# A change to a kernel

A Trainium2 kernel in Tile. Each change is traced through the code before it is run; then its result is given, and at the end why.

## The inputs

From the reference program:

~~~python
D_MODEL = 1024
BATCH = 1
SEQ = 256
DEPTH = 1
HEAD_DIM = 64
MOBA_HEADS = 8
MOBA_BLOCK = 256
MOBA_TOPK = 3
MOBA_Q_CHUNK = 8
DSA_HEADS = 8
DSA_TOPK = 256
DSA_Q_CHUNK = 16
IDX_HEADS = 8
IDX_DIM = 64
MEM_LEN = 256
X_HEADS = 4
X_HEAD_DIM = 128
ROPE_THETA = 10000.0
RMS_EPS = 1e-6
N_BRANCH = 3
MOBA_W = MOBA_HEADS * HEAD_DIM
DSA_W = DSA_HEADS * HEAD_DIM
X_W = X_HEADS * X_HEAD_DIM
IN_SIZES = (MOBA_W, MOBA_W, MOBA_W, MOBA_W, DSA_W, DSA_W, DSA_W, DSA_W,
            IDX_HEADS * IDX_DIM, IDX_DIM, IDX_HEADS, X_W, X_W, N_BRANCH * D_MODEL)
IN_WIDTH = 4 * MOBA_W + 4 * DSA_W + IDX_HEADS * IDX_DIM + IDX_DIM + IDX_HEADS + 2 * X_W + N_BRANCH * D_MODEL
kernel_name = 'hybrid_moba_dsa_xattn_gated_block'
NEG_INF = -jnp.inf
_drawn_inputs = setup_inputs
def setup_inputs(seed: int = 0) -> dict:
    key = jax.random.key(seed)
    ks = jax.random.split(key, 12)
    f32 = jnp.float32
    nrm = lambda k, shape, s: jax.random.normal(k, shape, f32) * s
    return {
        'x': nrm(ks[0], (BATCH, SEQ, D_MODEL), 1.0),
        'mem': nrm(ks[1], (BATCH, MEM_LEN, D_MODEL), 1.0),
        'g_in': 1.0 + nrm(ks[2], (DEPTH, D_MODEL), 0.02),
        'w_in': nrm(ks[3], (DEPTH, D_MODEL, IN_WIDTH), D_MODEL ** -0.5),
        'b_merge': nrm(ks[4], (DEPTH, N_BRANCH * D_MODEL), 0.1),
        'g_mem': 1.0 + nrm(ks[5], (DEPTH, D_MODEL), 0.02),
        'w_mem_kv': nrm(ks[6], (DEPTH, D_MODEL, 2 * X_W), D_MODEL ** -0.5),
        'w_up_moba': nrm(ks[7], (DEPTH, MOBA_W, D_MODEL), MOBA_W ** -0.5),
        'w_up_dsa': nrm(ks[8], (DEPTH, DSA_W, D_MODEL), DSA_W ** -0.5),
        'w_up_cross': nrm(ks[9], (DEPTH, X_W, D_MODEL), X_W ** -0.5),
        'w_out': nrm(ks[10], (DEPTH, D_MODEL, D_MODEL), D_MODEL ** -0.5),
        'g_final': 1.0 + nrm(ks[11], (D_MODEL,), 0.02),
    }
def setup_inputs(seed=0):
    import zlib
    import numpy as np
    out = dict(_drawn_inputs(seed))
    spreads = {}
    factors = {'g_in': 5.924, 'b_merge': 8.0, 'g_mem': 8.0, 'g_final': 2.828}
    for name, (base, spread) in spreads.items():
        noise = np.random.default_rng([zlib.crc32(name.encode()), seed]).standard_normal(out[name].shape)
        drawn = base * np.exp(spread * noise) if base else spread * noise
        out[name] = __import__('jax').numpy.asarray(drawn.astype(out[name].dtype))
    for name, factor in factors.items():
        out[name] = (out[name] * factor).astype(out[name].dtype)
    return out
~~~

## The kernel

This version passes the check below.

~~~python
from collections import defaultdict
from contextlib import ExitStack
import concourse.bass as bass
import concourse.tile as tile
from concourse import mybir
from concourse._compat import with_exitstack
F32 = mybir.dt.float32
F32R = mybir.dt.float32r
AF = mybir.ActivationFunctionType
OP = mybir.AluOpType
AX = mybir.AxisListType
P = 128
S = 256
D = 1024
NK = D // P
NH = 8
HD = 64
XH = 4
TOPK = 64
EPS = 1e-6
NEG = -1e30
TAKEN = -3e38
IN_BLOCKS = [
    ("i0", [(4096, 256), (4672, 8)]),
    ("i1", [(4352, 256), (4608, 64)]),
    ("mq", [(0, 512)]),
    ("mk0", [(512, 256)]),
    ("mk1", [(768, 256)]),
    ("mv", [(1024, 512)]),
    ("dq0", [(2048, 256)]),
    ("dq1", [(2304, 256)]),
    ("dk0", [(2560, 256)]),
    ("dk1", [(2816, 256)]),
    ("dv", [(3072, 512)]),
    ("xq0", [(4680, 256)]),
    ("xq1", [(4936, 256)]),
    ("mg0", [(1536, 256)]),
    ("mg1", [(1792, 256)]),
    ("dg0", [(3584, 256)]),
    ("dg1", [(3840, 256)]),
    ("xg0", [(5192, 256)]),
    ("xg1", [(5448, 256)]),
] + [(f"l{b}{c}", [(5704 + 1024 * b + 256 * c, 256)]) for b in range(3) for c in range(4)]
IN_BLOCKS = [
    (name + suffix, part)
    for name, parts in IN_BLOCKS
    for suffix, part in (
        (("", [(parts[0][0], P)]), ("+", [(parts[0][0] + P, P)]))
        if sum(c for _, c in parts) == 2 * P else (("", parts),)
    )
]
SPLIT_AHEAD = 3
LOAD_AHEAD = 6
WRAW = 4
WARM = 9
HALVED = 2
ORDER = (
    "mk0", "mk1", "i0", "dq0", "xq0", "i1", "dq1", "dk0", "dk1", "xk0", "xq1", "dv", "xk1",
    "xv", "mg0", "mg1", "dg0", "dg1", "xg0", "xg1", "l10", "l01", "l00", "u00", "l02", "u10",
    "l20", "l03", "u01", "u02", "u20", "l21", "u03", "l11", "u11", "l23", "u21", "l12", "l13",
    "l22", "u12", "u13", "u23", "u22",
)
LOAD_ROWS = 1
X_STATS = 6
IDX = (27.5, 30, 35)
TURNS = (('mq', 8.5, 15.5), ('mk', 13.5, 20.5), ('dq', 28, 33), ('dk', 33, 36))
M_PAIRS = ((23, 25.5), (24, 27.5), (26.5, 29.5), (29.5, 31.5))
D_PAIRS = ((43.5, 47.5), (46.5, 49.5), (51.5, 53.5), (54.5, 55.5))
X_HEADS = (41.5, 44.5, 49, 50.5)
GATES = 59.5
MEM = (1.5, 6, 11, 15, 21.5)
def block_places(blocks, nk):
    places, at = {}, 0
    for name, parts in blocks:
        n = sum(c for _, c in parts)
        places[name] = (at, n)
        at += P * nk * n
    return places
class Steps:
    def __init__(self):
        self.steps = []
        self.side = defaultdict(list)
        self.first = {}
        self.end = {}
    def add(self, load, mm):
        self.steps.append((load, mm))
    def at(self, step, fn, *args):
        self.side[step].append((fn, args))
@with_exitstack
def hybrid_layer_kernel(
    ctx: ExitStack,
    tc: tile.TileContext,
    x: bass.AP,
    xT: bass.AP,
    memT: bass.AP,
    x0g: bass.AP,
    w_in: bass.AP,
    w_kv: bass.AP,
    w_up: bass.AP,
    w_out: bass.AP,
    g_final: bass.AP,
    consts: bass.AP,
    out: bass.AP,
):
    nc = tc.nc
    const = ctx.enter_context(tc.tile_pool(name="const", bufs=1))
    raws = ctx.enter_context(tc.tile_pool(name="raws", bufs=4))
    ws = ctx.enter_context(tc.tile_pool(name="ws", bufs=SPLIT_AHEAD + 2))
    work = ctx.enter_context(tc.tile_pool(name="work", bufs=2))
    keep = ctx.enter_context(tc.tile_pool(name="keep", bufs=1))
    psum = ctx.enter_context(tc.tile_pool(name="psum", bufs=1, space=bass.MemoryType.PSUM))
    ctx.enter_context(tc.manual_schedule(engines={mybir.EngineType.PE, mybir.EngineType.Pool}))
    in_places = block_places(IN_BLOCKS, NK)
    plan = Steps()
    at = plan.at
    def k4(nm, dt=F32):
        return keep.tile([P, 4, S], dt, name=nm, tag="t4", bufs=6)
    cst = const.tile([P, 512], F32, name="cst")
    x_first = const.tile([P, S + 2 * NK + 24], F32, name="x_first")
    ones = const.tile([P, P], F32, name="ones")
    eps_t = const.tile([P, 1], F32, name="eps_t")
    tab = const.tile([P, 2, P], F32, name="tab")
    tabT = const.tile([P, 2, S], F32, name="tabT")
    bias_c = const.tile([P, 3 * P], F32, name="bias_c")
    iw = const.tile([P, 2, NH], F32, name="iw")
    rB = const.tile([P, S], F32, name="rB")
    mB = const.tile([P, S], F32, name="mB")
    xs_rstd = const.tile([P, 2], F32, name="xs_rstd")
    ident_r = const.tile([P, P], F32R, name="ident_r")
    x_rstd = const.tile([P, 2], F32, name="x_rstd")
    m_rstd = const.tile([P, 2], F32, name="m_rstd")
    tab0 = cst[:, 0:256].rearrange("p (t c) -> p t c", t=2)
    ident = cst[:, 256:384]
    causal = cst[:, 384:512]
    acts = {}
    def load_act(src_t, gcol, nm, pair, queue=nc.sync):
        if pair == 0:
            acts[nm, "raw"] = raws.tile([P, NK, S], F32, name=f"{nm}T", tag="xr", bufs=1)
            acts[nm] = [
                keep.tile([P, NK, S], F32R, name=f"{nm}{p}", tag=f"{nm}{p}") for p in ("hi", "lo")
            ]
        hi, lo = acts[nm]
        raw = acts[nm, "raw"][:, 2 * pair : 2 * pair + 2, :]
        if nm == "x" and pair == 0:
            nc.sync.dma_start(x_first, x0g)
            load_weights(0, 0)
            nc.sync.dma_start(raw[:, 1, :], src_t[:, 1, :])
            load_weights(0, 1)
        else:
            queue.dma_start(raw, src_t[:, 2 * pair : 2 * pair + 2, :])
        return lambda: split_act(raw, hi, lo, gcol, pair, nm)
    def split_act(raw, hi, lo, gcol, pair, nm):
        for j in range(2):
            k = 2 * pair + j
            g = x_first[:, S + gcol + k : S + gcol + k + 1]
            src = x_first[:, 0:S] if nm == "x" and k == 0 else raw[:, j, :]
            nc.scalar.activation(hi[:, k, :], src, AF.Copy, scale=g)
            nc.vector.scalar_tensor_tensor(
                lo[:, k, :], src, g, hi[:, k, :].bitcast(F32),
                op0=OP.mult, op1=OP.subtract,
            )
        if nm == "e":
            square_sum(raw, nm, pair)
    def square_sum(raw, nm, pair):
        sq = work.tile([P, 2, S], F32, name=f"{nm}sq{pair}", tag=("nat" if pair == 0 else "gate"),
                       bufs=3)
        nc.scalar.activation(sq, raw, AF.Square)
        if pair == 0:
            acts[nm, "sq"] = sq
        else:
            nc.vector.tensor_tensor(acts[nm, "sq"], acts[nm, "sq"], sq, op=OP.add)
    def row_sums(nm):
        ps = psum.tile([P, 512], F32, name=f"{nm}ss", tag="tp", bufs=1)
        for t in range(2):
            for j in range(2):
                nc.tensor.matmul(
                    ps[:, t : t + 1], acts[nm, "sq"][:, j, t * P : (t + 1) * P], ones[:, 0:1],
                    start=j == 0, stop=j == 1,
                )
        return ps[:, 0:2]
    def rsqrt(r, ss, nm):
        v, sd, e = (work.tile([P, 2], F32, name=f"{nm}n{i}", tag=f"n{i}") for i in range(3))
        nc.vector.tensor_scalar(v, ss, 1.0 / D, EPS, op0=OP.mult, op1=OP.add)
        nc.scalar.activation(sd, v, AF.Sqrt)
        nc.vector.reciprocal(r, sd)
        nc.vector.tensor_tensor(e, r, r, op=OP.mult)
        nc.vector.tensor_tensor(e, e, v, op=OP.mult)
        nc.vector.tensor_scalar(e, e, -0.5, 1.5, op0=OP.mult, op1=OP.add)
        nc.vector.tensor_tensor(r, r, e, op=OP.mult)
    loaded, halves = {}, {}
    last_hi = [None]
    def load_weights(s, j=None, queue=nc.sync):
        src, off, nk_all, n, k0, nk = plan.steps[s][0]
        if not j:
            loaded[s] = raws.tile([P, nk, n], F32, name=f"w{s}r", tag="wraw", bufs=WRAW)
        a, b = (0, nk) if j is None else (j, j + 1)
        v = bass.AP(
            tensor=src.tensor, offset=src.offset + off + (k0 + a) * n,
            ap=[[nk_all * n, P], [1, (b - a) * n]],
        )
        queue.dma_start(loaded[s][:, a:b, :].rearrange("p k n -> p (k n)"), v)
    def split_weights(s):
        raw = loaded.pop(s)
        shape = list(raw.shape)
        hi = ws.tile(shape, F32R, name=f"w{s}h", tag="whi")
        lo = ws.tile(shape, F32R, name=f"w{s}l", tag="wlo")
        part = 1 if s < HALVED else shape[1]
        for j in range(0, shape[1], part):
            ks = slice(j, j + part)
            last_hi[0] = nc.scalar.copy(hi[:, ks, :], raw[:, ks, :]).ins
            nc.vector.tensor_sub(lo[:, ks, :], raw[:, ks, :], hi[:, ks, :].bitcast(F32))
        halves[s] = (hi, lo)
    def product(ps, a, b, first, last):
        (ah, al), (bh, bl) = a, b
        nc.tensor.matmul(ps, ah, bh, start=first, stop=False)
        nc.tensor.matmul(ps, ah, bl, start=False, stop=False)
        nc.tensor.matmul(ps, al, bh, start=False, stop=last)
    accs = {}
    def acc_bank(nm):
        tag, bufs = {"mq1": ("sc", 2), "mk0": ("y", 1)}.get(nm[0:3], ("mm", 4))
        return psum.tile([P, 512], F32, name=f"{nm}ps", tag=tag, bufs=bufs)
    def acc_tiles(nm):
        accs[nm] = [acc_bank(f"{nm}_{t}") for t in range(2)]
    def gemm(nm, act, src, place, nk=NK):
        off, n = place
        plan.first[nm] = len(plan.steps)
        for k0 in range(0, nk, 2):
            def mm(w, half, k0=k0):
                if k0 + half == 0:
                    acc_tiles(nm)
                a = act()
                for kk in (half,):
                    k = k0 + kk
                    for t in range(2):
                        tok = slice(t * P, (t + 1) * P)
                        product(
                            accs[nm][t][:, :n], (a[0](k, tok), a[1](k, tok)),
                            (w[0][:, kk, :], w[1][:, kk, :]), k == 0, k == nk - 1,
                        )
            plan.add((src, off, nk, n, k0, 2), mm)
        plan.end[nm] = len(plan.steps)
    def products_t(ps, w, act, ks, nk, cols):
        a = act()
        for kk, k in enumerate(ks):
            product(
                ps, (w[0][:, kk, cols], w[1][:, kk, cols]),
                (a[0](k, slice(0, S)), a[1](k, slice(0, S))), k == 0, k == nk - 1,
            )
    def gemm_t(nm, act, src, off):
        plan.first[nm] = len(plan.steps)
        for f in range(2):
            def mm(w, half, f=f):
                if f + half == 0:
                    accs[nm] = acc_bank(nm).rearrange("p (f s) -> p f s", f=2)
                products_t(
                    accs[nm][:, f, :], [p[:, 4 * half : 4 * half + 4, :] for p in w],
                    act, range(4 * half, 4 * half + 4), NK, slice(0, P),
                )
            plan.add((src, off + f * P * NK * P, NK, P, 0, NK), mm)
        plan.end[nm] = len(plan.steps)
    def gemm_u(nm, act, src, off):
        plan.first[nm] = len(plan.steps)
        def mm(w, half):
            if half == 0:
                accs[nm] = acc_bank(nm).rearrange("p (f s) -> p f s", f=2)
            products_t(accs[nm][:, half, :], w, act, range(4), 4, slice(half * P, half * P + P))
        plan.add((src, off, 4, 2 * P, 0, 4), mm)
        plan.end[nm] = len(plan.steps)
    def gemm_kv(nm, off):
        for k0 in range(0, NK, 4):
            def mm(w, half, k0=k0):
                if k0 + half == 0:
                    accs[nm] = [acc_bank(f"{nm}_{f}")[:, 0:S] for f in range(2)]
                for f in range(2):
                    products_t(
                        accs[nm][f], [p[:, 2 * half : 2 * half + 2, :] for p in w], act_m,
                        range(k0 + 2 * half, k0 + 2 * half + 2), NK, slice(f * P, f * P + P),
                    )
            plan.add((w_kv, off, NK, 2 * P, k0, 4), mm)
        plan.end[nm] = len(plan.steps)
    def gemm_k(nm, act, src, place):
        off, n = place
        for k0 in range(0, NK, 2):
            def mm(w, half, k0=k0):
                if k0 + half == 0:
                    for hf in range(2):
                        accs[f"{nm}{hf}"] = [acc_bank(f"{nm}{hf}_{f}")[:, 0:S] for f in range(2)]
                for f in range(4):
                    products_t(
                        accs[f"{nm}{f // 2}"][f % 2], [p[:, half : half + 1, :] for p in w],
                        act, (k0 + half,), NK, slice(f * P, f * P + P),
                    )
            plan.add((src, off, NK, n, k0, 2), mm)
    def blocks_of(pair):
        return [lambda k, c, p=p: p[:, k, c] for p in pair]
    def act_x():
        return blocks_of(acts["x"])
    def act_m():
        return blocks_of(acts["e"])
    gated_y, u_split = {}, {}
    gemm("mv", act_x, w_in, in_places["mv"])
    gemm_k("mq", act_x, w_in, in_places["mq"])
    plan.steps = [plan.steps[4 * b + r] for r in range(4) for b in range(2)]
    plan.end.update({"mv": 7, "mq": 8, "mq0": 8, "mq1": 8})
    for nm in ORDER:
        if nm in ("i0", "i1", "dv"):
            gemm(nm, act_x, w_in, in_places[nm])
        elif nm == "xv":
            gemm(nm, act_m, w_kv, (P * NK * 512, 512))
        elif nm[0:2] == "xk":
            gemm_kv(nm, P * NK * 256 * int(nm[2]))
        elif nm[0] == "u":
            b, c = int(nm[1]), int(nm[2])
            gemm_u(nm, lambda b=b: blocks_of(gated_y[b]), w_up, (4 * b + c) * P * 4 * 256)
        else:
            gemm_t(nm, act_x, w_in, in_places[nm][0])
    end = plan.end
    def rope(z, nh, t, r, nm):
        w = nh * HD
        t1 = work.tile([P, 512], F32, name=f"{nm}t1", tag="t1")
        t2 = work.tile([P, 512], F32, name=f"{nm}t2", tag="t2")
        c = tab[:, t, 0:HD].unsqueeze(1).to_broadcast([P, nh, HD])
        s = tab[:, t, HD : 2 * HD].rearrange("p (a d) -> p a d", a=2)
        s = s.unsqueeze(1).to_broadcast([P, nh, 2, HD // 2])
        z3 = z.rearrange("p (h d) -> p h d", h=nh)
        sw = bass.AP(
            tensor=z.tensor, offset=z.offset + HD // 2,
            ap=[list(z.ap[0]), [HD, nh], [-(HD // 2), 2], [1, HD // 2]],
        )
        nc.vector.tensor_tensor(t1[:, :w].rearrange("p (h d) -> p h d", h=nh), z3, c, op=OP.mult)
        nc.vector.tensor_tensor(
            t2[:, :w].rearrange("p (h a d) -> p h a d", h=nh, a=2), sw, s, op=OP.mult
        )
        nc.vector.tensor_tensor(r, t1[:, :w], t2[:, :w], op=OP.add)
    def nat_tile(nm):
        return work.tile([P, 512], F32, name=nm, tag="nat", bufs=3)
    idx = {}
    def idx_evac0():
        for t in range(2):
            idx["nat", t] = nat_tile(f"iq{t}")
            z = accs["i0"][t]
            rope(z[:, 0:256], 4, t, idx["nat", t][:, 0:256], f"i0{t}")
            nc.vector.tensor_scalar(
                iw[:, t, :], z[:, 256:264], x_rstd[:, t : t + 1], float(NH**-0.5),
                op0=OP.mult, op1=OP.mult,
            )
    def idx_evac1():
        for t in range(2):
            z = accs["i1"][t]
            rope(z[:, 0:256], 4, t, idx["nat", t][:, 256:512], f"i1{t}")
            ik = work.tile([P, HD], F32, name=f"ik{t}", tag="ik")
            rope(z[:, 256:320], 1, t, ik, f"ik{t}")
            qs = idx["qs", t] = k4(f"iqs{t}", F32R).rearrange("p a b -> p (a b)").rearrange(
                "p (h d) -> p h d", h=NH
            )
            ks = work.tile([P, 2, P], F32R, name=f"iks{t}", tag="iks")
            q3 = idx["nat", t].rearrange("p (h d) -> p h d", h=NH)
            nc.scalar.copy(qs[:, :, 0:HD], q3)
            nc.vector.tensor_sub(qs[:, :, HD:P], q3, qs[:, :, 0:HD].bitcast(F32))
            nc.scalar.copy(ks[:, 0, 0:HD], ik)
            nc.vector.tensor_sub(ks[:, 0, HD:P], ik, ks[:, 0, 0:HD].bitcast(F32))
            nc.gpsimd.tensor_copy(ks[:, 1, 0:HD], ks[:, 0, HD:P])
            nc.gpsimd.tensor_copy(ks[:, 1, HD:P], ks[:, 0, 0:HD])
            idx["ks", t] = ks
    def idx_transpose(t):
        if t == 0:
            idx["q"] = [k4(f"iqT{j}", F32R) for j in range(2)]
            idx["k"] = keep.tile([P, 2, S], F32R, name="ikT", tag="ikT")
            for nm in ("sel", "acc", "wk"):
                idx[nm] = keep.tile([P, 3 * P], F32, name=nm, tag=nm)
        tok = slice(t * P, (t + 1) * P)
        for j in range(2):
            tp = psum.tile([P, 4, P], F32R, name=f"iqt{t}{j}", tag="sc", bufs=2)
            for g in range(4):
                nc.tensor.transpose(tp[:, g, :], idx["qs", t][:, 4 * j + g, :], ident_r)
            nc.scalar.copy(idx["q"][j][:, :, tok], tp)
        tp = psum.tile([P, 2, S], F32R, name=f"ikt{t}", tag="sc", bufs=2)
        for j in range(2):
            nc.tensor.transpose(tp[:, j, 0:P], idx["ks", t][:, j, :], ident_r)
        nc.vector.tensor_copy(idx["k"][:, :, tok], tp[:, :, 0:P])
    PARTS = ((0, slice(0, P)), (1, slice(P, 3 * P)))
    def scores(tiles, nm, b):
        q, k = ([big[nm + x, p] for p in range(2)] for x in "qk")
        for q0, c, n in ((0, 0, P), (P, P, S)):
            for i, (qp, kp) in enumerate(((0, 0), (0, 1), (1, 0))):
                for e in range(2):
                    own = slice(HD * e, HD * e + HD)
                    nc.tensor.matmul(
                        tiles[e][:, c : c + n], q[qp][own, b, q0 : q0 + P], k[kp][own, b, 0:n],
                        start=i == 0, stop=i == 2,
                    )
    def idx_head(g):
        lg = psum.tile([P, 512], F32, name=f"lg{g}", tag="sc", bufs=2)
        q = idx["q"][g // 4][:, g % 4, :]
        for q0, q1, c, n in ((0, P, 0, P), (P, S, P, S)):
            for j in range(2):
                nc.tensor.matmul(
                    lg[:, c : c + n], q[:, q0:q1], idx["k"][:, j, 0:n], start=j == 0, stop=j == 1
                )
        rl = work.tile([P, 3 * P], F32, name=f"rl{g}", tag="ms")
        nc.scalar.activation(rl, lg[:, : 3 * P], AF.Relu, scale=HD**-0.5)
        acc = idx["acc"]
        for t, c in PARTS:
            nc.vector.scalar_tensor_tensor(
                acc[:, c], rl[:, c], iw[:, t, g : g + 1], (bias_c if g == 0 else acc)[:, c],
                op0=OP.mult, op1=OP.add,
            )
    def idx_round(r):
        src, wk = idx["acc" if r == 0 else "wk"], idx["wk"]
        m8 = [work.tile([P, 8], F32, name=f"m8_{r}{t}", tag="m8", bufs=4) for t in range(2)]
        for t, c in PARTS:
            nc.vector.max(m8[t], src[:, c])
        for t, c in PARTS:
            nc.vector.match_replace(
                out=wk[:, c], in_to_replace=m8[t], in_values=src[:, c], imm_value=TAKEN
            )
    def idx_select():
        sel = idx["sel"]
        nc.vector.tensor_scalar(sel, idx["wk"], TAKEN / 2, NEG, op0=OP.is_gt, op1=OP.mult)
        nc.vector.tensor_add(sel, sel, bias_c)
    big = {}
    def qk_evac(nm, hf):
        if hf == 0:
            big[nm] = k4(f"{nm}T")
        dst, z = big[nm][:, 2 * hf : 2 * hf + 2, :], accs[f"{nm}{hf}"]
        if nm == "mq":
            for f in range(2):
                nc.scalar.copy(dst[:, f, :], z[f])
        else:
            nc.scalar.copy(dst, z)
    def qk_swap(nm):
        sw = work.tile([P, 4, S], F32, name=f"{nm}sw", tag="sw", bufs=1)
        for p in range(0, P, 32):
            nc.sync.dma_start(sw[p : p + 32], big[nm][p ^ 32 : (p ^ 32) + 32])
        big[nm, "sw"] = sw
    def qk_rope(nm):
        q, sw = big[nm], big.pop((nm, "sw"))
        cos, sin = (tabT[:, j, :].unsqueeze(1).to_broadcast([P, 4, S]) for j in range(2))
        nc.vector.tensor_tensor(q, q, cos, op=OP.mult)
        nc.vector.tensor_tensor(sw, sw, sin, op=OP.mult)
        nc.vector.tensor_tensor(q, q, sw, op=OP.add)
    def qk_halves(nm):
        hi, lo = (
            keep.tile([P, 4, S], F32R, name=f"{nm}{p}", tag=f"{nm[1]}{p}") for p in ("hi", "lo")
        )
        nc.scalar.copy(hi, big[nm])
        nc.vector.tensor_sub(lo, big[nm], hi.bitcast(F32))
        big[nm, 0], big[nm, 1] = hi, lo
    def pair_rows(r):
        return r.unsqueeze(1).to_broadcast([P, 2, S])
    def xk_evac(hf):
        if hf == 0:
            big["xk"] = (k4("xkh", F32R), k4("xkl", F32R))
        kh, kl = (p[:, 2 * hf : 2 * hf + 2, :] for p in big["xk"])
        sk = work.tile([P, 2, S], F32, name=f"xk{hf}", tag="nat", bufs=3)
        for f in range(2):
            nc.vector.tensor_tensor(sk[:, f, :], accs[f"xk{hf}"][f], mB, op=OP.mult)
        nc.scalar.copy(kh, sk)
        nc.vector.tensor_sub(kl, sk, kh.bitcast(F32))
    def xq_evac(hf):
        if hf == 0:
            big["xq"] = raws.tile([P, 2, 4, S], F32R, name="xqT", tag="xr", bufs=1)
        z = accs[f"xq{hf}"]
        qh, ql = (big["xq"][:, p, 2 * hf : 2 * hf + 2, :] for p in range(2))
        nc.scalar.copy(qh, z)
        nc.vector.tensor_sub(ql, z, qh.bitcast(F32))
    def xv_evac():
        big["xv"] = [
            k4(nm, F32R).rearrange("p a b -> p (a b)").rearrange("p (t d) -> p t d", t=2)
            for nm in ("xvh", "xvl")
        ]
        for t in range(2):
            z, r = accs["xv"][t], m_rstd[:, t : t + 1]
            vh, vl = (p[:, t, :] for p in big["xv"])
            nc.scalar.activation(vh, z, AF.Copy, scale=r)
            nc.vector.scalar_tensor_tensor(
                vl, z, r, vh.bitcast(F32), op0=OP.mult, op1=OP.subtract
            )
    def v_evac(nm):
        big[nm] = keep.tile([P, 2, NH, 2, HD], F32R, name=nm, tag="vv")
        for t in range(2):
            z, r = accs[nm][t], x_rstd[:, t : t + 1]
            z = z.rearrange("p (h d) -> p h d", h=NH)
            vh, vl = (big[nm][:, t, :, p, :] for p in range(2))
            nc.scalar.activation(vh, z, AF.Copy, scale=r)
            nc.vector.scalar_tensor_tensor(
                vl, z, r, vh.bitcast(F32), op0=OP.mult, op1=OP.subtract
            )
    prs = {}
    def self_scores(nm, b, bias):
        tiles = [
            psum.tile([P, 512], F32, name=f"{nm}sc{2 * b + e}", tag="sc", bufs=2) for e in range(2)
        ]
        scores(tiles, nm, b)
        for hd, sc in zip((2 * b, 2 * b + 1), tiles):
            ms = work.tile([P, 3 * P], F32, name=f"{nm}ms{hd}", tag="ms")
            st = work.tile([P, 6], F32, name=f"{nm}st{hd}", tag="st", bufs=4)
            pr = work.tile([P, 4 * P], F32, name=f"{nm}pr{hd}", tag="pr", bufs=4)
            for t, c in PARTS:
                nc.vector.tensor_tensor_reduce(
                    out=ms[:, c], in0=sc[:, c], in1=bias()[:, c], op0=OP.add, op1=OP.min,
                    scale=-(HD**-0.5), scalar=3e38, accum_out=st[:, t : t + 1],
                )
                big["last_exp"] = nc.scalar.activation(
                    pr[:, c], ms[:, c], AF.Exp, bias=st[:, t : t + 1], scale=-1.0,
                    accum_out=st[:, 2 + t : 3 + t],
                )
            prs[nm, hd] = (pr, st)
    def self_scale(nm, hd):
        pr, st = prs[nm, hd]
        nc.vector.reciprocal(st[:, 4:6], st[:, 2:4])
        for t, c in PARTS:
            nc.gpsimd.tensor_scalar_mul(pr[:, c], pr[:, c], st[:, 4 + t : 5 + t])
    def self_transpose(nm, hd):
        pr, _ = prs.pop((nm, hd))
        ph, pl = prs[nm, "t", hd] = [
            work.tile([P, 3 * P], F32R, name=f"{nm}p{p}{hd}", tag=f"pt{p}") for p in "hl"
        ]
        tp = psum.tile([P, 512], F32, name=f"{nm}tp{hd}", tag="tp", bufs=1)
        for q in range(3):
            nc.tensor.transpose(tp[:, q * P : (q + 1) * P], pr[:, q * P : (q + 1) * P], ident)
        nc.scalar.copy(ph, tp[:, 0 : 3 * P])
        nc.vector.tensor_sub(pl, tp[:, 0 : 3 * P], ph.bitcast(F32))
    def self_values(nm, hd):
        pt, v = prs.pop((nm, "t", hd)), big[nm + "v"]
        b, e = hd // 2, hd % 2
        if hd == 0:
            big[nm + "y"] = k4(f"{nm}yT")
        if e == 0:
            big[nm + "ya"] = psum.tile([P, 2, S], F32, name=f"{nm}ya{b}", tag="y", bufs=1)
        ya = big[nm + "ya"][:, e, :]
        for k, o, c in ((0, slice(0, S), slice(0, S)), (1, slice(P, S), slice(S, 3 * P))):
            for i, p in enumerate(pt):
                nc.tensor.matmul(
                    ya[:, o], v[:, k, hd, :, :], p[:, c], start=k + i == 0, stop=k + i == 2
                )
        own, other = (slice(HD * i, HD * i + HD) for i in (e, 1 - e))
        y = big[nm + "y"][own, b, :]
        nc.scalar.copy(y, ya[other, :])
        nc.vector.tensor_tensor(y, y, ya[own, :], op=OP.add)
    def cross_scores(hd):
        sc = psum.tile([P, 2, S], F32, name=f"xsc{hd}", tag="sc", bufs=2)
        kT = [p[:, hd, :] for p in big["xk"]]
        for t in range(2):
            tok = slice(t * P, (t + 1) * P)
            product(sc[:, t, :], [big["xq"][:, p, hd, tok] for p in range(2)], kT, True, True)
        st = work.tile([P, 6], F32, name=f"xst{hd}", tag="st", bufs=4)
        nc.vector.tensor_reduce(st[:, 0:2], sc, axis=AX.X, op=OP.max, negate=True)
        nc.vector.tensor_tensor(st[:, 0:2], st[:, 0:2], xs_rstd, op=OP.mult)
        pr = work.tile([P, 4 * P], F32, name=f"xpr{hd}", tag="pr", bufs=4)
        pr3 = pr.rearrange("p (t c) -> p t c", t=2)
        for t in range(2):
            big["last_exp"] = nc.scalar.activation(
                pr3[:, t, :], sc[:, t, :], AF.Exp, bias=st[:, t : t + 1],
                scale=xs_rstd[:, t : t + 1], accum_out=st[:, 2 + t : 3 + t],
            )
        prs["x", hd] = (pr3, st)
    def cross_scale(hd):
        pr, st = prs["x", hd]
        nc.vector.reciprocal(st[:, 4:6], st[:, 2:4])
        for t in range(2):
            nc.gpsimd.tensor_scalar_mul(pr[:, t, :], pr[:, t, :], st[:, 4 + t : 5 + t])
    def cross_transpose(hd):
        pr, _ = prs["x", hd]
        tp = psum.tile([P, 512], F32, name=f"xpt{hd}", tag="tp", bufs=1)
        for k in range(2):
            for t in range(2):
                c = k * S + t * P
                nc.tensor.transpose(tp[:, c : c + P], pr[:, t, k * P : (k + 1) * P], ident)
        ph = work.tile([P, 2, S], F32R, name=f"xph{hd}", tag="t1")
        pl = work.tile([P, 2, S], F32R, name=f"xpl{hd}", tag="gate", bufs=3)
        tp3 = tp.rearrange("p (k c) -> p k c", k=2)
        nc.scalar.copy(ph, tp3)
        nc.vector.tensor_sub(pl, tp3, ph.bitcast(F32))
        prs["x", hd] = (ph, pl)
    def cross_values(hd):
        pt = prs.pop(("x", hd))
        if hd == 0:
            big["xy"] = keep.tile([P, NK, S], F32, name="yxT", tag="elo")
        ya = psum.tile([P, 512], F32, name=f"xya{hd}", tag="y", bufs=1)
        fs = slice(hd * P, (hd + 1) * P)
        for k in range(2):
            product(
                ya[:, 0:S], [p[:, k, fs] for p in big["xv"]], [p[:, k, :] for p in pt],
                k == 0, k == 1,
            )
        nc.vector.tensor_copy(big["xy"][:, hd, :], ya[:, 0:S])
    def gate_norm(nm, hf):
        zn = work.tile([P, 2, S], F32, name=f"{nm}zn{hf}", tag="nat", bufs=3)
        nc.vector.tensor_tensor(zn, accs[f"{nm}{hf}"], pair_rows(rB), op=OP.mult)
        big[nm, hf] = zn
    def gate_apply(nm, b, hf, yT):
        if hf == 0:
            gated_y[b] = (k4(f"{nm}yh", F32R), k4(f"{nm}yl", F32R))
        yh, yl = gated_y[b]
        zn = big.pop((nm, hf))
        fs = slice(2 * hf, 2 * hf + 2)
        sg = work.tile([P, 2, S], F32, name=f"{nm}sg{hf}", tag="t2")
        with tc.issue_after(big["last_exp"].ins):
            nc.scalar.activation(sg, zn, AF.Sigmoid)
        nc.gpsimd.tensor_tensor(zn, zn, big[yT][:, fs, :], op=OP.mult)
        nc.vector.tensor_tensor(sg, sg, zn, op=OP.mult)
        nc.scalar.copy(yh[:, fs, :], sg)
        nc.vector.tensor_sub(yl[:, fs, :], sg, yh[:, fs, :].bitcast(F32))
    gts = {}
    def logit_evac(b, c):
        z = accs[f"l{b}{c}"]
        gt = work.tile([P, 2, S], F32, name=f"gt{b}{c}", tag="gate", bufs=3)
        nc.vector.tensor_tensor(gt, z, pair_rows(rB), op=OP.mult)
        for f in range(2):
            j = S + 2 * NK + 8 * b + 2 * c + f
            nc.scalar.activation(gt[:, f, :], gt[:, f, :], AF.Sigmoid, bias=x_first[:, j : j + 1])
        gts[b, c] = gt
        if (b, c) == (2, 3):
            nc.scalar.activation(ss[:, 7:8], gt[:, 1, 0:1], AF.Sqrt)
    def up_evac(b, c):
        gt, z = gts.pop((b, c)), accs[f"u{b}{c}"]
        if (b, c) == (0, 0):
            big["u"] = keep.tile([P, NK, S], F32, name="u", tag="ehi")
        u = big["u"][:, 2 * c : 2 * c + 2, :]
        nc.vector.tensor_tensor(u if b == 0 else gt, z, gt, op=OP.mult)
        if b:
            adder = nc.vector if (b, c) == (2, 3) else nc.gpsimd
            adder.tensor_tensor(u, u, gt, op=OP.add)
    def u_halves(c):
        us = k4(f"us{c}", F32R)
        u = big["u"][:, 2 * c : 2 * c + 2, :]
        nc.scalar.copy(us[:, 0:2, :], u)
        nc.vector.tensor_sub(us[:, 2:4, :], u, us[:, 0:2, :].bitcast(F32))
        u_split[c] = us
    ss = const.tile([P, 8], F32, name="ss")
    def load_tail():
        big["gf"] = gf = work.tile([P, D], F32, name="gf", tag="sw", bufs=1)
        nc.sync.dma_start(
            gf, bass.AP(tensor=g_final.tensor, offset=g_final.offset, ap=[[0, P], [1, D]])
        )
        big["xn"] = keep.tile([P, 2, D], F32, name="xn", tag="elo")
        for t in range(2):
            nc.sync.dma_start(big["xn"][:, t, :], x[t * P : (t + 1) * P, :])
    def out_acc(c, t, lo, hi):
        if lo and ("o", c, t) not in accs:
            accs["o", c, t] = psum.tile([P, 512], F32, name=f"o{c}{t}h", tag="sc", bufs=2)
        return accs["o", c, t][:, 0 : hi - lo] if lo else accs[f"o{c}"][t][:, lo:hi]
    def out_piece(c, t, q, w, lo, hi):
        us = u_split[q]
        tok = slice(t * P, (t + 1) * P)
        for kk in range(2):
            product(
                out_acc(c, t, lo, hi), (us[:, kk, tok], us[:, 2 + kk, tok]),
                (w[0][:, kk, lo:hi], w[1][:, kk, lo:hi]),
                q + kk == 0, (q, kk) == (3, 1),
            )
    def out_evac(c, t, lo, hi, col):
        xs = big["xn"][:, t, c * 512 + lo : c * 512 + hi]
        nc.vector.tensor_add(xs, out_acc(c, t, lo, hi), xs)
        junk = work.tile([P, 512], F32, name=f"junk{t}{c}{lo}", tag="t1")
        nc.scalar.activation(
            junk[:, 0 : hi - lo], xs, AF.Square, accum_out=ss[:, 4 * t + col : 4 * t + col + 1]
        )
        if c == 0:
            nc.gpsimd.tensor_tensor(xs, xs, big["gf"][:, 0:512], op=OP.mult)
    def out_partial(t, n):
        part = ss[:, 4 * t + 3 : 4 * t + 4]
        nc.vector.tensor_reduce(part, ss[:, 4 * t : 4 * t + n], axis=AX.X, op=OP.add)
        nc.vector.tensor_scalar(part, part, 1.0 / D, EPS, op0=OP.mult, op1=OP.add)
    def out_norm(t, n):
        fs = work.tile([P, 2], F32, name=f"fs{t}", tag="fs")
        nc.scalar.activation(
            fs[:, 1:2], ss[:, 4 * t + n : 4 * t + n + 1], AF.Sqrt,
            bias=ss[:, 4 * t + 3 : 4 * t + 4], scale=1.0 / D,
        )
        nc.vector.reciprocal(fs[:, 0:1], fs[:, 1:2])
        rows = out[t * P : (t + 1) * P, :]
        x0, x1 = (big["xn"][:, t, c * 512 : (c + 1) * 512] for c in range(2))
        nc.scalar.activation(x0, x0, AF.Copy, scale=fs[:, 0:1])
        nc.vector.scalar_tensor_tensor(
            x1, x1, fs[:, 0:1], big["gf"][:, 512:1024], op0=OP.mult, op1=OP.mult
        )
        nc.scalar.dma_start(rows[:, 0:512], x0)
        nc.sync.dma_start(rows[:, 512:1024], x1)
    def out_place(c, q):
        return (w_out, c * P * NK * 512, NK, 512, 2 * q, 2)
    for c in range(2):
        for q in range(2):
            def mm(w, half, c=c, q=q):
                if q + half == 0:
                    acc_tiles(f"o{c}")
                for lo, hi in ((0, 256), (256, 512)) if (c, half) == (1, 1) else ((0, 512),):
                    out_piece(c, half, q, w, lo, hi)
            plan.add(out_place(c, q), mm)
    tail_w = {}
    for c in range(2):
        for q in range(2, 4):
            def mm(w, half, c=c, q=q):
                if half:
                    return
                tail_w[c, q] = w
                out_piece(c, 0, q, w, 0, 512)
                if q == 3:
                    out_evac(c, 0, 0, 512, c)
                    if c == 0:
                        out_partial(0, 1)
                if (c, q) != (1, 3):
                    return
                out_norm(0, 1)
                for lo, hi, cc, col in ((0, 512, 0, 0), (0, 256, 1, 1), (256, 512, 1, 2)):
                    for q2 in range(2, 4):
                        out_piece(cc, 1, q2, tail_w[cc, q2], lo, hi)
                    out_evac(cc, 1, lo, hi, col)
                    if col == 1:
                        out_partial(1, 2)
                out_norm(1, 2)
            plan.add(out_place(c, q), mm)
    at(end["i0"], idx_evac0)
    at(end["i1"], idx_evac1)
    for t in range(2):
        at(IDX[0] + t, idx_transpose, t)
    for g in range(NH):
        at(IDX[1] + g / 2, idx_head, g)
    for r in range(TOPK // 8):
        at(IDX[2] + r, idx_round, r)
    at(IDX[2] + TOPK // 8, idx_select)
    for nm, swap, turn in TURNS:
        for hf in range(2):
            at(end[f"{nm}{hf}"], qk_evac, nm, hf)
        at(swap, qk_swap, nm)
        at(turn, qk_rope, nm)
        at(turn + 0.5, qk_halves, nm)
    at(end["mq"] + 0.5, v_evac, "mv")
    at(end["dv"], v_evac, "dv")
    def attend(nm, starts, bias):
        for b, (s0, s1) in enumerate(starts):
            at(s0, self_scores, nm, b, bias)
            for e in range(2):
                at(s0 + 0.5 + 0.5 * e, self_scale, nm, 2 * b + e)
                at(s1 + e, self_transpose, nm, 2 * b + e)
                at(s1 + 1 + e, self_values, nm, 2 * b + e)
    attend("m", M_PAIRS, lambda: bias_c)
    attend("d", D_PAIRS, lambda: idx["sel"])
    x_rows = []
    def load_rows():
        for t in range(2):
            rows = keep.tile([P, 4, S], F32, name=f"x_rows{t}", tag=("khi", "klo")[t])
            rows = rows.rearrange("p a b -> p (a b)")
            nc.sync.dma_start(rows, x[t * P : (t + 1) * P, :])
            x_rows.append(rows)
    def start_stats():
        sums = work.tile([P, 2], F32, name="xss", tag="xss", bufs=1)
        for t in range(2):
            junk = work.tile([P, D], F32, name=f"xjunk{t}", tag="sw", bufs=1)
            nc.scalar.activation(junk, x_rows[t], AF.Square, accum_out=sums[:, t : t + 1])
        rsqrt(x_rstd, sums, "x")
        nc.vector.tensor_scalar_mul(xs_rstd, x_rstd, float(P**-0.5))
        nc.vector.tensor_copy(ident_r, ident)
        for t in range(2):
            nc.vector.tensor_scalar_mul(tab[:, t, :], tab0[:, t, :], x_rstd[:, t : t + 1])
    def make_bias():
        nc.gpsimd.memset(bias_c[:, P : 2 * P], 0.0)
        nc.gpsimd.tensor_copy(bias_c[:, 0:P], causal)
        nc.gpsimd.tensor_copy(bias_c[:, 2 * P : 3 * P], causal)
    def rstd_rows(rstd, dst, nm):
        tp = psum.tile([P, 512], F32, name=f"{nm}t", tag="tp", bufs=1)
        for t in range(2):
            nc.tensor.transpose(
                tp[:, t * P : (t + 1) * P], rstd[:, t : t + 1].to_broadcast([P, P]), ident
            )
        nc.vector.tensor_copy(dst, tp[:, 0:S])
    at(LOAD_ROWS, load_rows)
    at(X_STATS, start_stats)
    at(X_STATS, make_bias)
    at(X_STATS + 2, rstd_rows, x_rstd, rB, "rB")
    at(
        X_STATS + 2.5, nc.vector.tensor_tensor, tabT, tabT,
        rB.unsqueeze(1).to_broadcast([P, 2, S]), OP.mult,
    )
    mem_split = {}
    def mem_load(pair):
        mem_split[pair] = load_act(memT, NK, "e", pair)
    for pair, s0 in enumerate(MEM[0:4]):
        at(s0, mem_load, pair)
        at(s0 + 3, lambda p=pair: mem_split[p]())
    def mem_stats():
        rsqrt(m_rstd, row_sums("e"), "e")
    at(MEM[4], mem_stats)
    at(MEM[4] + 2, rstd_rows, m_rstd, mB, "mB")
    for hf in range(2):
        at(end[f"xk{hf}"], xk_evac, hf)
        at(end[f"xq{hf}"], xq_evac, hf)
    at(end["xv"], xv_evac)
    for hd, h0 in enumerate(X_HEADS):
        at(h0, cross_scores, hd)
        at(h0 + 0.5, cross_scale, hd)
        at(h0 + 2, cross_transpose, hd)
        at(h0 + 3.5, cross_values, hd)
    for b, nm in enumerate(("mg", "dg", "xg")):
        for hf in range(2):
            e = end[f"{nm}{hf}"]
            at(e, gate_norm, nm, hf)
            at(max(e + 1, GATES + 2 * b + hf), gate_apply, nm, b, hf, nm[0] + "y")
        for c in range(4):
            at(end[f"l{b}{c}"], logit_evac, b, c)
            at(end[f"u{b}{c}"], up_evac, b, c)
    for c in range(4):
        at(end[f"u2{c}"] + 0.5, u_halves, c)
    at(end["u01"], load_tail)
    nc.vector.memset(ones, 1.0)
    nc.vector.memset(eps_t, EPS)
    nc.scalar.copy(ss[:, 3:4], eps_t)
    n = len(plan.steps)
    warm = psum.tile([P, 512], F32, name="warm", tag="tp", bufs=1)
    for _ in range(WARM):
        nc.tensor.matmul(warm[:, 0:P], ones, ones, start=True, stop=True)
    first = [load_act(xT, 0, "x", 0)]
    load_weights(1, 0)
    load_weights(1, 1)
    first.append(load_act(xT, 0, "x", 1))
    load_weights(2)
    def load_late():
        with tc.issue_after(last_hi[0]):
            load_weights(3, queue=nc.scalar)
            first.append(load_act(xT, 0, "x", 2, nc.scalar))
        load_weights(4)
        load_weights(5)
        first.append(load_act(xT, 0, "x", 3))
    for s in range(-SPLIT_AHEAD, n):
        p, rest = divmod(s + SPLIT_AHEAD, 2)
        if p < 4 and not rest:
            first[p]()
        if s == 4:
            nc.sync.dma_start(cst, consts[:, 0:512])
            nc.sync.dma_start(tabT.rearrange("p t c -> p (t c)"), consts[:, 512:1024])
        for fn, args in plan.side.pop(s, []):
            fn(*args)
        if LOAD_AHEAD <= s + LOAD_AHEAD < n:
            load_weights(s + LOAD_AHEAD)
        if s + SPLIT_AHEAD < n:
            split_weights(s + SPLIT_AHEAD)
            if s + SPLIT_AHEAD == 0:
                load_late()
        if s >= 0:
            w = halves.pop(s)
            plan.steps[s][1](w, 0)
            for fn, args in plan.side.pop(s + 0.5, []):
                fn(*args)
            plan.steps[s][1](w, 1)
    assert not plan.side
def kernel(x, mem, g_in, w_in, b_merge, g_mem, w_mem_kv, w_up_moba, w_up_dsa, w_up_cross, w_out,
           g_final):
    import numpy as np
    import concourse.bacc as bacc
    from concourse.bass_utils import run_bass_kernel_spmd
    def rows(w):
        return np.asarray(w).reshape(-1, P, w.shape[-1]).transpose(1, 0, 2)
    def blocks(w, parts):
        r = rows(w)
        return [
            np.concatenate([r[:, :, a : a + n] for a, n in p], axis=2).reshape(-1) for p in parts
        ]
    quarters = [[(256 * c, 256)] for c in range(4)]
    halves = [[(0, 512)], [(512, 512)]]
    inv = np.power(10000.0, -np.arange(32) * (2.0 / 64))
    ang = np.arange(S)[:, None] * inv[None, :]
    cos, sin = np.cos(ang), np.sin(ang)
    tab = np.concatenate([cos, cos, -sin, sin], axis=1).astype(np.float32)
    consts = np.zeros((P, 1024), np.float32)
    consts[:, 0:256] = tab.reshape(2, P, P).transpose(1, 0, 2).reshape(P, 256)
    half = np.tile(np.concatenate([-sin.T, sin.T]), (2, 1))
    consts[:, 512:1024] = np.concatenate([np.tile(cos.T, (4, 1)), half], axis=1)
    consts[:, 256:384] = np.eye(P, dtype=np.float32)
    consts[:, 384:512] = np.where(np.arange(P)[None, :] > np.arange(P)[:, None], NEG, 0.0)
    x0, m0 = np.asarray(x)[0], np.asarray(mem)[0]
    arrays = {
        "x": x0,
        "xT": rows(x0.T),
        "memT": rows(m0.T),
        "x0g": np.concatenate(
            [x0.T[0:P], np.asarray(g_in)[0].reshape(NK, P).T, np.asarray(g_mem)[0].reshape(NK, P).T,
             np.asarray(b_merge)[0].reshape(3 * NK, P).T],
            axis=1,
        ),
        "w_in": np.concatenate(blocks(np.asarray(w_in)[0], [p for _, p in IN_BLOCKS])),
        "w_kv": np.concatenate(
            blocks(np.asarray(w_mem_kv)[0], [[(0, 256)], [(256, 256)], [(512, 512)]])
        ),
        "w_up": np.concatenate(
            [b for w in (w_up_moba, w_up_dsa, w_up_cross) for b in blocks(np.asarray(w)[0], quarters)]
        ),
        "w_out": np.concatenate(blocks(np.asarray(w_out)[0], halves)),
        "g_final": np.asarray(g_final),
        "consts": consts,
    }
    arrays = {n: np.ascontiguousarray(a) for n, a in arrays.items()}
    nc = bacc.Bacc("TRN2", target_bir_lowering=False, num_devices=1)
    args = [
        nc.dram_tensor(n, a.shape, mybir.dt.from_np(a.dtype), kind="ExternalInput").ap()
        for n, a in arrays.items()
    ]
    args.append(nc.dram_tensor("out", (S, D), F32, kind="ExternalOutput").ap())
    with tile.TileContext(nc) as tc:
        hybrid_layer_kernel(tc, *args)
    r = run_bass_kernel_spmd(nc, [arrays], core_ids=[0])
    return r.results[0]["out"].reshape(1, S, D)
~~~

## The check

Each version is built for the chip and then run in the instruction-level simulator with its race detector on. The run must end, and the outputs must be finite and agree with the reference within bounds. A version can fail by a data race, a semaphore race, a deadlock, NaN or inf, wrong values, a read of memory that it has not written, or a refusal by the build. The simulator fills memory that was never written with NaN and refuses most reads of bytes that still belong to an earlier tile. Tile gives a tile its slot at its first write; tiles of one tag take their slots in the order in which the code first writes them, while other ready work may be reordered; a deadlock over slots is found when the kernel is built. The race detector takes semaphore waits and drains, with what follows from them, as order. Queue order serves between TensorE's matmuls and transposes, except in the row-tile case below; on another engine it does not order a compute instruction's write after an earlier compute instruction's read, whatever the distance. It also counts as data races, when nothing orders them, two engines on one PSUM bank and 32-partition quadrant, reads included; two matmuls from different row tiles of one tiling mode into one bank and quadrant; and two Pool instructions in which different Q7 cores both read or both write the same 16 partitions, the cores being counted from each operand's start partition. A wait on an engine's compute instruction covers its earlier compute instructions. Most reads of SBUF or PSUM bytes last written under another tensor's name are refused, padding included.

## Change 1, to the kernel above

~~~diff
--- before.py
+++ after.py
@@ -170,7 +170,7 @@
         else:
             nc.vector.tensor_tensor(acts[nm, "sq"], acts[nm, "sq"], sq, op=OP.add)
     def row_sums(nm):
-        ps = psum.tile([P, 512], F32, name=f"{nm}ss", tag="tp", bufs=1)
+        ps = psum.tile([P, 512], F32, name=f"{nm}ss", tag="tp", bufs=2)
         for t in range(2):
             for j in range(2):
                 nc.tensor.matmul(
@@ -204,7 +204,7 @@
         shape = list(raw.shape)
         hi = ws.tile(shape, F32R, name=f"w{s}h", tag="whi")
         lo = ws.tile(shape, F32R, name=f"w{s}l", tag="wlo")
-        part = 1 if s < HALVED else shape[1]
+        part = 1 if s < HALVED + 2 else shape[1]
         for j in range(0, shape[1], part):
             ks = slice(j, j + part)
             last_hi[0] = nc.scalar.copy(hi[:, ks, :], raw[:, ks, :]).ins
@@ -217,7 +217,7 @@
         nc.tensor.matmul(ps, al, bh, start=False, stop=last)
     accs = {}
     def acc_bank(nm):
-        tag, bufs = {"mq1": ("sc", 2), "mk0": ("y", 1)}.get(nm[0:3], ("mm", 4))
+        tag, bufs = {"mq1": ("sc", 2), "mk0": ("y", 1)}.get(nm[0:3], ("mm", 3))
         return psum.tile([P, 512], F32, name=f"{nm}ps", tag=tag, bufs=bufs)
     def acc_tiles(nm):
         accs[nm] = [acc_bank(f"{nm}_{t}") for t in range(2)]
@@ -229,13 +229,12 @@
                 if k0 + half == 0:
                     acc_tiles(nm)
                 a = act()
-                for kk in (half,):
-                    k = k0 + kk
+                k = k0 + half
+                for i, (p, q) in enumerate(((0, 0), (0, 1), (1, 0))):
                     for t in range(2):
-                        tok = slice(t * P, (t + 1) * P)
-                        product(
-                            accs[nm][t][:, :n], (a[0](k, tok), a[1](k, tok)),
-                            (w[0][:, kk, :], w[1][:, kk, :]), k == 0, k == nk - 1,
+                        nc.tensor.matmul(
+                            accs[nm][t][:, :n], a[p](k, slice(t * P, (t + 1) * P)),
+                            w[q][:, half, :], start=k + i == 0, stop=k + i == nk + 1,
                         )
             plan.add((src, off, nk, n, k0, 2), mm)
         plan.end[nm] = len(plan.steps)
@@ -374,7 +373,7 @@
             for g in range(4):
                 nc.tensor.transpose(tp[:, g, :], idx["qs", t][:, 4 * j + g, :], ident_r)
             nc.scalar.copy(idx["q"][j][:, :, tok], tp)
-        tp = psum.tile([P, 2, S], F32R, name=f"ikt{t}", tag="sc", bufs=2)
+        tp = psum.tile([P, 2, S], F32R, name=f"ikt{t}", tag="tp", bufs=2)
         for j in range(2):
             nc.tensor.transpose(tp[:, j, 0:P], idx["ks", t][:, j, :], ident_r)
         nc.vector.tensor_copy(idx["k"][:, :, tok], tp[:, :, 0:P])
@@ -516,7 +515,7 @@
         ph, pl = prs[nm, "t", hd] = [
             work.tile([P, 3 * P], F32R, name=f"{nm}p{p}{hd}", tag=f"pt{p}") for p in "hl"
         ]
-        tp = psum.tile([P, 512], F32, name=f"{nm}tp{hd}", tag="tp", bufs=1)
+        tp = psum.tile([P, 512], F32, name=f"{nm}tp{hd}", tag="tp", bufs=2)
         for q in range(3):
             nc.tensor.transpose(tp[:, q * P : (q + 1) * P], pr[:, q * P : (q + 1) * P], ident)
         nc.scalar.copy(ph, tp[:, 0 : 3 * P])
@@ -559,10 +558,12 @@
         pr, st = prs["x", hd]
         nc.vector.reciprocal(st[:, 4:6], st[:, 2:4])
         for t in range(2):
-            nc.gpsimd.tensor_scalar_mul(pr[:, t, :], pr[:, t, :], st[:, 4 + t : 5 + t])
+            nc.scalar.activation(
+                pr[:, t, :], pr[:, t, :], AF.Copy, scale=st[:, 4 + t : 5 + t]
+            )
     def cross_transpose(hd):
         pr, _ = prs["x", hd]
-        tp = psum.tile([P, 512], F32, name=f"xpt{hd}", tag="tp", bufs=1)
+        tp = psum.tile([P, 512], F32, name=f"xpt{hd}", tag="tp", bufs=2)
         for k in range(2):
             for t in range(2):
                 c = k * S + t * P
@@ -759,7 +760,7 @@
         nc.gpsimd.tensor_copy(bias_c[:, 0:P], causal)
         nc.gpsimd.tensor_copy(bias_c[:, 2 * P : 3 * P], causal)
     def rstd_rows(rstd, dst, nm):
-        tp = psum.tile([P, 512], F32, name=f"{nm}t", tag="tp", bufs=1)
+        tp = psum.tile([P, 512], F32, name=f"{nm}t", tag="tp", bufs=2)
         for t in range(2):
             nc.tensor.transpose(
                 tp[:, t * P : (t + 1) * P], rstd[:, t : t + 1].to_broadcast([P, P]), ident
@@ -807,7 +808,7 @@
     nc.vector.memset(eps_t, EPS)
     nc.scalar.copy(ss[:, 3:4], eps_t)
     n = len(plan.steps)
-    warm = psum.tile([P, 512], F32, name="warm", tag="tp", bufs=1)
+    warm = psum.tile([P, 512], F32, name="warm", tag="tp", bufs=2)
     for _ in range(WARM):
         nc.tensor.matmul(warm[:, 0:P], ones, ones, start=True, stop=True)
     first = [load_act(xT, 0, "x", 0)]
~~~

### Trace

1. Hunks in order.
 - `row_sums`: tag `tp` goes from 1 to 2 buffers.
 - `split_weights`: `part = 1 if s < HALVED + 2`, so steps 2 and 3 are also split one k block at a time.
 - `acc_bank`: the default becomes `("mm", 3)` where it was 4; `sc` stays at 2 and `y` at 1.
 - `gemm`: `product` is unrolled, with the two token tiles inside the three hi/lo terms and new start/stop tests.
 - `idx_transpose`: the `ikt` tile moves from `sc` to `tp`, 2 buffers.
 - `self_transpose`, `cross_transpose`, `rstd_rows`, `warm`: `tp` with 2 buffers.
 - `cross_scale`: `nc.gpsimd.tensor_scalar_mul` becomes `nc.scalar.activation(..., AF.Copy, scale=...)`.

2. PSUM space. Every PSUM tile is at most [P, 512] fp32 or the same bytes, which is 2 KiB, one bank. Before: `mm` 4 + `sc` 2 + `y` 1 + `tp` 1 = 8. After: 3 + 2 + 1 + 2 = 8. The Trainium skill's PSUM page gives 8 banks per partition, so the pool fits. The `tp` sites are `row_sums`, `ikt`, `self_transpose`, `cross_transpose`, `rstd_rows` and `warm`, and all six now say `bufs=2`. No space refusal comes from here.

3. The split of steps 2 and 3. Their tiles come from `mv` and `mq`, loads with `nk` = 2 and n = 512, so `shape` is [128, 2, 512]. With `part` = 1 the loop runs j = 0 and j = 1, `ks` = 0:1 and 1:2, and both blocks of `hi` and `lo` are covered. `last_hi[0]` is taken by `load_late` right after split 0, before splits 1 to 3 overwrite it. Each `tensor_sub` reads the `hi` block written just before it in the same trip. Nothing is left unwritten.

4. The `gemm` rewrite. For nk = 8, `start=k + i == 0` holds only at k = 0, i = 0, once for each t. `stop=k + i == nk + 1` is 9, reached only at k = 7, i = 2. The pairs (0,0), (0,1), (1,0) with `a[p]` and `w[q]` give hi·hi, hi·lo and lo·hi, as `product` did. Could the alternation of t clear another group's bits? The two accumulators are separate `acc_bank` tiles, each a whole bank, and the skill's PSUM page limits the cleared region to the one bank written. The sums are the same terms in the same order per bank.

5. `cross_scale` on ScalarE. `pr` is the [P, 2, 256] view `pr3` in SBUF, and `st[:, 4 + t : 5 + t]` is a [P, 1] fp32 operand, legal as a scale. `AF.Copy` with such a scale is already the form in `v_evac`. The operand `st[:, 4:6]` is written by `nc.vector.reciprocal(st[:, 4:6], st[:, 2:4])` just above, and Tile tracks that dependency across engines. In-place reading and writing of the same elements covers one pattern exactly. No fault there.

6. The smaller `mm` ring is the remaining place. Which accumulators are live together? The first eight steps come from `gemm("mv", ...)` and `gemm_k("mq", ...)`, interleaved by `plan.steps = [plan.steps[4 * b + r] for r in range(4) for b in range(2)]`. The order is thus mv r0, mq r0, mv r1, mq r1, mv r2, mq r2, mv r3, mq r3, as steps 0 to 7.

7. Tags for these. `mv` calls `acc_bank("mv_0")` and `acc_bank("mv_1")`; `nm[0:3]` is "mv_", absent from the dict, so `mm`. `mq` calls `acc_bank(f"{nm}{hf}_{f}")`: "mq0_0" and "mq0_1" have the key "mq0", also absent, so `mm`; "mq1_0" and "mq1_1" have the key "mq1", so `sc`. The simultaneous `mm` demand is mv_0, mv_1, mq0_0, mq0_1: four tiles against three slots.

8. First trips by hand.
 - Step 0, half 0: the first matmul writes mv_0 (slot 0), and the next writes mv_1 (slot 1).
 - Step 1, half 0: f = 0 writes mq0_0 (slot 2). f = 1 then writes mq0_1, whose turn in the ring needs a slot freed by mv_0, mv_1 or mq0_0.
 
9. When could one be freed? mv_0 and mv_1 are accumulated by the matmuls of steps 0, 2, 4 and 6 and are read by `v_evac`, placed by `at(end["mq"] + 0.5, v_evac, "mv")` at 8.5. mq0_0 is accumulated in steps 1, 3, 5 and 7 and is read by `qk_evac` at `end["mq0"]` = 8. Every one of these needs matmuls later than the write of mq0_1 in step 1.

10. Could TensorE run the later matmuls first? `tc.manual_schedule(engines={mybir.EngineType.PE, mybir.EngineType.Pool})` keeps PE in the order written, and the skill's TensorE page says that matmuls start and complete in program order. The f = 1 product of step 1 is followed on PE by the rest of step 1 and by steps 2 to 7. So mq0_1's first matmul waits for a release that depends on matmuls behind it in the same queue. Even a reordering would not help mq0_0's release before the `mv` steps finish, and nothing in the code moves `v_evac` earlier.

11. The other rings, briefly. `ikt` in `tp` is copied out by `tensor_copy` in the same call, so it frees promptly, and `sc` is relieved by one tile. `tp` with two slots has more room than before. `warm` is never read; its release follows its nine matmuls. In the later steps the `mm` ring of three would carry two-bank `gemm`, `gemm_kv` and one-bank `gemm_t` groups, but that point is never reached.

12. Weighing. The arithmetic of `gemm`, the split, the ScalarE scale and the eight banks hold up. The `mm` ring of three cannot hold the four accumulators that the interleaved `mv`/`mq` start opens in steps 0 and 1, and the cycle does not depend on timing. The forecast is a slot deadlock, found when the kernel is built, ahead of any numeric or race outcome.

Verdict before the run: it deadlocks (chance of passing: 2 in 100).

### Result

The version deadlocked.

~~~text
DeadlockException: Deadlock detected!
Tile mq0_1ps_188 (needed by I-194, InstMatmult from kernel.py::215) is waiting for a slot of tag 'mm' of pool 'psum' (bufs=3); all of that tag's slots are held by mq0_0ps_187, mv_0ps_159, mv_1ps_160.
Tile w6h_243 (needed by I-245, InstTensorCopy from kernel.py::210) is waiting for a slot of tag 'whi' of pool 'ws' (bufs=5); all of that tag's slots are held by w1h_135, w2h_145, w3h_153, w4h_183, w5h_221.
Tile w10r_273 (needed by I-274, InstDMACopy from kernel.py::201) is waiting for a slot of tag 'wraw' of pool 'raws' (bufs=4); all of that tag's slots are held by w6r_151, w7r_181, w8r_219, w9r_241.
If the tiles on a line above must be live at the same time, raise bufs= for their tag or give some of them another tag.
  line 900, in kernel: with tile.TileContext(nc) as tc:
~~~

## Trying a fix

Steps 7 to 10 found it: mq0_1ps_188 waits at I-194 while mq0_0ps_187, mv_0ps_159 and mv_1ps_160 hold the three `mm` slots. The output stage repeats the slip: `o0` and `o1` keep four banks open. Both need idle `tp` banks, since a fourth `mm` makes nine.

~~~diff
--- before.py
+++ after.py
@@ -218,5 +218,7 @@
     accs = {}
     def acc_bank(nm):
-        tag, bufs = {"mq1": ("sc", 2), "mk0": ("y", 1)}.get(nm[0:3], ("mm", 3))
+        tag, bufs = {
+            "mq0": ("tp", 2), "mq1": ("sc", 2), "mk0": ("y", 1), "o1_": ("tp", 2),
+        }.get(nm[0:3], ("mm", 3))
         return psum.tile([P, 512], F32, name=f"{nm}ps", tag=tag, bufs=bufs)
     def acc_tiles(nm):
~~~

`mq0` takes both `tp` slots after the warm matmuls and leaves them at step 8, before `rstd_rows`; `o1` takes them after the last transposes. The total stays at eight banks. The main risk is the gates: three `nat` slots leave dg1, xg0 and xg1 holding all three `mm` banks until `gate_apply` of `mg` runs. That work needs no later matmul and Pool has nothing blocking ahead of it, so a pass is expected. Chance of passing: 85 in 100.

The patched version passed the check.

The run confirms that the build no longer deadlocks and that the check passes; the patched version was not run on a chip. It cures the fault and keeps the change whole. The first `rstd_rows`, at step 8, now waits for a `tp` slot that an `mq0` copy releases. "Both need idle `tp` banks" is too strong: `y` is idle until `mk0`. Only one `tp` slot waits for `warm`. No run tested the `o1_` line alone.

## Why change 1 failed

The rule is the message's: a tile waits until a slot of its tag is released, so a tag needs as many slots as it has tiles that must be open before the first of them can be released. Four `mm` slots met that before the change, at the start and again for `o0` and `o1` at the end. The `whi` and `wraw` lines are likely consequences of the stalled step 1, whose weights cannot be released.

On a chip. The build stops while the instructions are being ordered, so no program exists and nothing reaches a chip.

The trace in hindsight. The forecast was right, and steps 7 to 9 decided it. Step 10 errs in "Even a reordering would not help mq0_0's release before the `mv` steps finish": mq0_0 takes only products of steps 1, 3, 5 and 7 and is read by `qk_evac`, so no `mv` product is an input to its release; the written PE order binds it, with the five `whi` slots that the steps of both groups share. That `manual_schedule` keeps this order rests on the call's name, a guess the deadlock supports. The trace did not foresee the `whi` and `wraw` lines, and step 11 did not count the four tiles of `o0` and `o1`, which the code opens together. The patched version keeps step 4's rewritten `gemm`, step 5's ScalarE scale, step 3's finer split and the two-slot `tp` ring, and passes with them together; none was run alone.

To carry over. When a change lowers the `bufs` of a tag in any pool, list the tiles of that tag that the code opens before the first of them can be released, at every place in the kernel, and compare each count with the new `bufs`. In PSUM this is a check apart from the eight-bank total, and interleaved matmul groups are one place to look.
